# A change to a kernel

A Trainium2 kernel in raw Bass. Each change is traced through the code before it is run; then its result is given, and at the end why.

## The inputs

From the reference program:

~~~python
D_MODEL = 1024
BATCH = 1
SEQ = 1024
DEPTH = 1
CHUNK = 64
N_META = 16
SSD_PAD = (-N_META) % CHUNK
D_MIX = 2 * D_MODEL
D_A = D_MIX // 4
D_B = D_MIX // 2
D_C = D_MIX // 4
CONV_A_K = 3
SSM_HEAD_DIM = 64
SSM_HEADS = D_B // SSM_HEAD_DIM
SSM_GROUPS = 2
SSM_HPG = SSM_HEADS // SSM_GROUPS
SSM_STATE = 128
SSM_CONV_K = 4
CONF_K = 31
NORM_EPS = 1e-6
LN_EPS = 1e-5
IN_SIZES = [D_A, D_A, D_A, D_A,
            D_B, D_B, SSM_GROUPS * SSM_STATE, SSM_GROUPS * SSM_STATE, SSM_HEADS,
            D_C, D_C, D_C]
N_IN = int(sum(IN_SIZES))
IN_SPLITS = [int(v) for v in np.cumsum(IN_SIZES)[:-1]]
kernel_name = "hybrid_conv_ssd_conformer_trunk"
_drawn_inputs = setup_inputs
def setup_inputs(seed: int = 0) -> dict:
    key = jax.random.key(seed)
    ks = jax.random.split(key, 20)
    f32 = jnp.float32
    x = jax.random.normal(ks[0], (BATCH, SEQ, D_MODEL), f32)
    meta = jax.random.normal(ks[1], (N_META, D_MODEL), f32)
    pre_g = 1.0 + 0.05 * jax.random.normal(ks[2], (DEPTH, D_MODEL), f32)
    post_g = 1.0 + 0.05 * jax.random.normal(ks[3], (DEPTH, D_MODEL), f32)
    w_in = jax.random.normal(ks[4], (DEPTH, D_MODEL, N_IN), f32) * D_MODEL ** -0.5
    w_out = jax.random.normal(ks[5], (DEPTH, D_MIX, D_MODEL), f32) * D_MIX ** -0.5
    conv_a_w = jax.random.normal(ks[6], (DEPTH, CONV_A_K, D_A), f32) * CONV_A_K ** -0.5
    n_xbc = D_B + 2 * SSM_GROUPS * SSM_STATE
    ssm_conv_w = jax.random.normal(ks[7], (DEPTH, SSM_CONV_K, n_xbc), f32) * SSM_CONV_K ** -0.5
    ssm_conv_b = 0.02 * jax.random.normal(ks[8], (DEPTH, n_xbc), f32)
    dt0 = jnp.exp(jax.random.uniform(ks[9], (DEPTH, SSM_HEADS), f32, math.log(1e-3), math.log(1e-1)))
    dt_bias = dt0 + jnp.log(-jnp.expm1(-dt0))
    a_log = jnp.log(jax.random.uniform(ks[10], (DEPTH, SSM_HEADS), f32, 1.0, 16.0))
    d_skip = 1.0 + 0.1 * jax.random.normal(ks[11], (DEPTH, SSM_HEADS), f32)
    ssm_norm_g = 1.0 + 0.05 * jax.random.normal(ks[12], (DEPTH, D_B), f32)
    conf_conv_w = jax.random.normal(ks[13], (DEPTH, CONF_K, D_C), f32) * CONF_K ** -0.5
    conf_conv_b = 0.02 * jax.random.normal(ks[14], (DEPTH, D_C), f32)
    conf_ln_g = 1.0 + 0.05 * jax.random.normal(ks[15], (DEPTH, D_C), f32)
    conf_ln_b = 0.02 * jax.random.normal(ks[16], (DEPTH, D_C), f32)
    return {"x": x, "meta": meta, "pre_g": pre_g, "post_g": post_g, "w_in": w_in, "w_out": w_out,
            "conv_a_w": conv_a_w, "ssm_conv_w": ssm_conv_w, "ssm_conv_b": ssm_conv_b,
            "dt_bias": dt_bias, "a_log": a_log, "d_skip": d_skip, "ssm_norm_g": ssm_norm_g,
            "conf_conv_w": conf_conv_w, "conf_conv_b": conf_conv_b,
            "conf_ln_g": conf_ln_g, "conf_ln_b": conf_ln_b}
def setup_inputs(seed=0):
    import zlib
    import numpy as np
    out = dict(_drawn_inputs(seed))
    spreads = {}
    factors = {'ssm_conv_b': 3.322,
     'conf_conv_b': 8.0,
     'conf_ln_g': 5.828,
     'conf_ln_b': 27.045,
     'ssm_norm_g': 3.367}
    for name, (base, spread) in spreads.items():
        noise = np.random.default_rng([zlib.crc32(name.encode()), seed]).standard_normal(out[name].shape)
        drawn = base * np.exp(spread * noise) if base else spread * noise
        out[name] = __import__('jax').numpy.asarray(drawn.astype(out[name].dtype))
    for name, factor in factors.items():
        out[name] = (out[name] * factor).astype(out[name].dtype)
    return out
~~~

## The kernel

This version passes the check below. Parts that the changes do not touch are left out, as marked.

~~~python
from contextlib import ExitStack
import concourse.bass as bass
from concourse import mybir
ALU = mybir.AluOpType
ACT = mybir.ActivationFunctionType
F32 = mybir.dt.float32
F32R = mybir.dt.float32r
P = 128
D = 1024
META = 16
SEQ = 1024
L = META + SEQ
KD = D // P
TOK = SEQ // P
D_A = D_C = 512
D_B = 1024
N_A, N_B, N_C = D_A // P, D_B // P, D_C // P
N_Y = N_A + N_B + N_C
HEADS, HD = 16, 64
GROUPS = 2
HPG = HEADS // GROUPS
GT = N_B // GROUPS
KA, KS, KC = 3, 4, 31
HALF = 512
NORM_EPS, LN_EPS = 1e-6, 1e-5
FULL = [(0, 348), (348, 346), (694, 346)]
REAL = [(META, HALF), (META + HALF, HALF)]
CREDIT = 1
class Phase:
    def __init__(self, before, rounds, slots, chunks, banks=None):
        self.rounds, self.slots, self.chunks = rounds, slots, chunks
        self.tile0 = before.tile0 + before.rounds * len(before.slots) if before else 0
        self.chunk0 = before.chunk0 + before.rounds * before.per_round if before else 0
# ... lines 34 to 36 left out
    def tile(self, i, p):
        return self.tile0 + i * len(self.slots) + p
    def chunk(self, i, q):
        return self.chunk0 + i * self.per_round + q
    def first(self, p):
        return sum(map(len, self.chunks[:p]))
# ... lines 43 to 45 left out
PH_FIRST = Phase(None, 1, [0, 1, 2], [FULL] * 3)
PH_XC = Phase(PH_FIRST, 3, [0, 1, 2, 0, 1], [FULL] * 5)
PH_X3 = Phase(PH_XC, 1, [0, 1, 2], [FULL] * 3)
PH_AS = Phase(PH_X3, 4, [0, 1, 0, 1], [FULL, FULL, REAL, REAL], [0, 1, 2, 0, 1, 2, 0, 1, 2, 3])
# ... lines 50 to 52 left out
BY_TOKEN = (6, 7)
# ... lines 54 to 56 left out
PRM = {}
# ... lines 58 to 60 left out
    PRM[_name] = (sum(n for _, n in PRM.values()), _n)
N_PRM = sum(n for _, n in PRM.values())
def hybrid_mixer_kernel(nc, xT, x, w_tiles, params, post_g, acum_dram, out):
    ctx = ExitStack()
    BASE = 288
    def at(name, offset, shape, dtype=F32):
        return nc.alloc_sbuf_tensor_at(name, shape, dtype, offset=4 * (BASE + offset))
    h_hi = at("h_hi", 0, [P, KD, L], F32R)
# ... lines 69 to 76 stand in the diff
    lo_a = at("lo_a", YA, [P, N_A, SEQ], F32R)
    lo_b = at("lo_b", XBC, [P, N_B, L], F32R)
    lo_c = at("lo_c", YC, [P, N_C, SEQ], F32R)
# ... lines 80 to 82 left out
    w_raw = at("w_raw", o, [P, 3, 1024])
    w_lo = at("w_lo", o, [P, 3, 1024], F32R)
    w_hi = at("w_hi", o + 3072, [P, 3, 1024], F32R)
# ... lines 86 to 92 stand in the diff
                        ("credits", [P, 16])]:
        n = 1
        for s in shape[1:]:
# ... lines 96 to 98 left out
    ones_d, ones_c, ones, tri, ident, mask4 = (small[n] for n in ("ones_d", "ones_c", "ones", "tri", "ident", "mask4"))
    prm, cur_ssm, cur_conf, cur_a = (small[n] for n in ("prm", "cur_ssm", "cur_conf", "cur_a"))
    dts, cur_dt, a_neg, dt_dec, r_b, ssq, ssq0, r_out, r_in, r_c, credits = (
        small[n] for n in ("dts", "cur_dt", "a_neg", "dt_dec", "r_b", "ssq", "ssq0", "r_out", "r_in", "r_c", "credits"))
    W = o
    x_in = at("x_in", KD * L, [P, KD, L])
# ... lines 105 to 121 stand in the diff
    ea = at("ea", W + 4096, [P, N_B, P])
    xd = [at("xd0", W + 5120, [P, HPG, HD]), at("xd1", W + 8368, [P, HPG, HD])]
    xdd = [at("xdd0", W + 5632, [P, HPG, HD]), at("xdd1", W + 8880, [P, HPG, HD])]
# ... lines 125 to 127 left out
    ytmp = at("ytmp", W + 9392, [P, GT, P])
# ... lines 129 to 131 left out
    sqs = at("sqs", W + 3072, [P, SEQ])
    csq = at("csq", W + 4096, [P, N_C, SEQ])
    diag_c = at("diag_c", W + 8192, [P, TOK, P])
# ... lines 135 to 144 stand in the diff
        return ctx.enter_context(nc.semaphore(name))
    prm_in, w_in = sem("prm_in"), [sem(f"w_in{s}") for s in range(3)]
    xch_in = [sem(f"xch_in{n}") for n in range(3)]
    consts = sem("consts")
    sq_done, stat_done, sd_done, diag_done, rbc_done, hn_done, hhi_done, h_ready = map(
        sem, ("sq_done", "stat_done", "sd_done", "diag_done", "rbc_done", "hn_done", "hhi_done", "h_ready"))
    whi_done, wlo_done = sem("whi_done"), sem("wlo_done")
    in_done, in_evac = sem("in_done"), sem("in_evac")
    dve_step = sem("dve_step")
    dtT_done, dt_abs, dt_act, sp_abs, dt_den, dt_ready = map(
# ... lines 155 to 161 stand in the diff
    turn_done, bcb_done, xd_done, m_done, scan_done, y_done, st_done = map(
        sem, ("turn_done", "bcb_done", "xd_done", "m_done", "scan_done", "y_done", "st_done"))
    au_done, aconv_done, ab_done, ya_done = map(sem, ("au_done", "aconv_done", "ab_done", "ya_done"))
    cmean_done, cmid_done, csq_done, cvar_done, csd_done, cdiag_done, crbc_done, cnorm_done, csilu_done, yc_done = map(
        sem, ("cmean_done", "cmid_done", "csq_done", "cvar_done", "csd_done", "cdiag_done", "crbc_done",
              "cnorm_done", "csilu_done", "yc_done"))
    zb_done, sqs_done, bms_done, bsd_done, rb_done = map(sem, ("zb_done", "sqs_done", "bms_done", "bsd_done", "rb_done"))
    yhi_done, ylo_done, out_done, pass_done, part_done, sum_done = map(
        sem, ("yhi_done", "ylo_done", "out_done", "pass_done", "part_done", "sum_done"))
    ssq_done, ssq0_done, osd_done, x_tm_in, pg_in, scaled_done, fin_done, saved = (
        sem("ssq_done"), sem("ssq0_done"), sem("osd_done"), [sem("x_tm_in0"), sem("x_tm_in1")], sem("pg_in"),
# ... lines 173 to 191 left out
    def _(eng):
        def load_w(slot, tile):
            src = w_tiles[tile] if isinstance(tile, int) else w_tiles[bass.ds(tile, 1)].rearrange("o p n -> p (o n)")
# ... lines 195 to 200 left out
        def next_w(ph, i, p):
            eng.wait_ge(in_done, ph.chunk(i, ph.first(p)))
            last = p + 1 == len(ph.slots)
# ... lines 204 to 212 left out
        eng.dma_start(acum_dram, acum_rows[:]).then_inc(rows_saved, 16)
        eng.wait_ge(rows_saved, 16)
        eng.wait_ge(scan_done, CREDIT)
        def load_decays(m):
            for g in range(GROUPS):
# ... lines 218 to 223 stand in the diff
                eng.dma_start(ea[HD * h:HD * (h + 1)], src.partition_broadcast(HD)).then_inc(ea_in, 16)
        with eng.Fori(0, PH_AS.rounds) as j:
            load_decays(j * 2)
# ... lines 227 to 275 left out
        eng.affine_select(out=ident[:], in_=ident[:], compare_op=ALU.not_equal, fill=1.0, base=0,
                          pattern=[[-1, P]], channel_multiplier=1).then_inc(consts, 1)
        eng.affine_select(out=tri[:], in_=tri[:], compare_op=ALU.is_ge, fill=0.0, base=0,
                          pattern=[[1, P]], channel_multiplier=-1).then_inc(consts, 1)
        eng.affine_select(out=mask4[:, 2:4, :], in_=mask4[:, 2:4, :], compare_op=ALU.is_ge, fill=0.0, base=0,
                          pattern=[[0, 2], [1, P]], channel_multiplier=-1).then_inc(consts, 1)
    @block.scalar
    def _(eng):
# ... lines 284 to 287 left out
        def split_next(ph, i, p):
            if p + 1 < len(ph.slots):
                split_w(ph.slots[p + 1], ph.loads(i, p + 1))
            else:
                split_w(0, ph.loads0[0] + (i + 1) * ph.slots.count(0) + 1)
        def evac(ph, i, q, dst, func=ACT.Copy, rows=P, bias=0.0):
            p = next(p for p in range(len(ph.slots) - 1, -1, -1) if q >= ph.first(p))
            a, w = ph.chunks[p][q - ph.first(p)]
            eng.wait_ge(in_done, ph.chunk(i, q) + 1)
            act(dst, ps[0:rows, ph.banks[q], 0:w], func, bias=bias).then_inc(in_evac, 1)
# ... lines 298 to 303 left out
        def rms(n):
            eng.wait_ge(stat_done, n + 1)
            act(r_in[:, 3 * n:3 * n + 3], ps[:, bO, 3 * n:3 * n + 3], ACT.Sqrt, bias=prm_col("norm_eps")).then_inc(sd_done, 1)
        def head_in(n):
            a, w = FULL[n]
            eng.wait_ge(hn_done, n + 1)
            act(h_hi[:, :, a:a + w], x_in[:, :, a:a + w], ACT.Copy).then_inc(hhi_done, 1)
        def first_out(n):
            a, w = FULL[n]
# ... lines 313 to 319 stand in the diff
        split_w(0, 1)
        rms(0)
        squares(1)
# ... lines 323 to 333 left out
        split_w(0, 2)
        eng.wait_ge(dt_abs, 1)
        act(sp[1][:], sp[0][:], ACT.Abs).then_inc(sp_abs, 1)
# ... lines 337 to 386 stand in the diff
                    act(e[g][:], e[g][:], ACT.Exp).then_inc(exp_done, 1)
            def exp_off(m):
# ... lines 389 to 395 stand in the diff
                a, w = FULL[q]
                lo, s = max(a, META - PAD_A), META - PAD_A
                eng.wait_ge(in_done, ph.chunk(j, q) + 1)
                act(t1[:, lo - s:a + w - s], ps[:, ph.banks[q], lo - a:w], ACT.Copy).then_inc(in_evac, 1)
                if q == 1:
                    exps(m)
            exp_off(m)
            split_next(ph, j, 1)
            eng.wait_ge(ab_done, CREDIT + j)
# ... lines 405 to 412 stand in the diff
                a, w = REAL[q]
                evac(ph, j, 6 + q, t2[:, a:a + w])
                if q == 0:
# ... lines 416 to 499 left out
    def _(eng):
        mm = eng.matmul
# ... lines 502 to 509 left out
        def chunk(ph, i, p, q, bank, a, w):
            if q == ph.first(p):
                eng.wait_ge(wlo_done, ph.tile(i, p) + 1)
            eng.wait_ge(in_evac, ph.chunk(i, q) - 2)
            products(ph.slots[p], bank, a, w)
        def tile(ph, i, p, between=()):
            for n, (a, w) in enumerate(ph.chunks[p]):
                q = ph.first(p) + n
                chunk(ph, i, p, q, ph.banks[q], a, w)
                if n < len(between) and between[n]:
                    between[n]()
# ... lines 521 to 528 left out
        def spread(n):
            eng.wait_ge(diag_done, n + 1)
            for c, a in enumerate(stat_tokens(0, FULL[n][1])):
                last = mm(ps[:, 4 + n, a:a + P], ones[:], diag_in[:, c, :], start=True, stop=True)
            last.then_inc(rbc_done, 1)
        def first(n, p):
            eng.wait_ge(h_ready, n + 1)
            if n == 0:
                eng.wait_ge(wlo_done, p + 1)
            else:
                eng.wait_ge(in_evac, 3 * n + p - 2)
            products(p, p, *FULL[n])
# ... lines 541 to 552 left out
        eng.wait_ge(in_evac, 8)
        eng.transpose(ps[0:META, bO, 0:HEADS], dt_cm[:, 0:META], ident[0:HEADS, 0:HEADS])
        for m in range(TOK):
            last = eng.transpose(ps[:, bO, HEADS * (m + 1):HEADS * (m + 2)], dt_cm[:, META + m * P:META + (m + 1) * P],
                                 ident[0:HEADS, 0:HEADS])
        last.then_inc(dtT_done, 1)
# ... lines 559 to 597 stand in the diff
                last.then_inc(turn_done, 1)
            def scan(m, g):
                eng.wait_ge(m_done, m * GROUPS + g + 1)
                eng.wait_ge(y_done, CREDIT + m * GROUPS + g)
# ... lines 602 to 604 left out
                if g == 0:
                    eng.wait_ge(bcb_done, m + 1)
                eng.wait_ge(st_done, m * GROUPS + g + 1)
                for t in range(GT):
                    mm(ps[:, bO, P * t:P * (t + 1)],
                       state[:, HPG * g + 2 * t:HPG * g + 2 * t + 2, :].rearrange("p h d -> p (h d)"),
                       bc_st[:, 2 + g, :], start=True, stop=True)
# ... lines 612 to 622 stand in the diff
            for n in range(N_C):
                last = mm(ps[:, bX + h, :], ones_c[:], y_c[:, n, HALF * h:HALF * (h + 1)], start=(n == 0), stop=(n == N_C - 1))
        last.then_inc(cmean_done, 1)
        tile(PH_Z0, 0, 0)
        tile(PH_Z0, 0, 1)
        eng.wait_ge(csq_done, N_C)
        for t in range(TOK):
            for n in range(N_C):
                last = mm(ps[:, bX, t:t + 1], csq[:, n, P * t:P * (t + 1)], ones_c[:, 0:1], start=(n == 0), stop=(n == N_C - 1))
        last.then_inc(cvar_done, 1)
        tile(PH_Z0, 0, 2)
        eng.wait_ge(cdiag_done, 1)
        for h in range(2):
            last = mm(ps[:, bY + h, :], ones[:], diag_c[:, 4 * h:4 * h + 4, :].rearrange("p t l -> p (t l)"), start=True, stop=True)
# ... lines 637 to 641 left out
        for t in range(TOK):
            last = mm(ps[:, bX, t:t + 1], sqs[:, P * t:P * (t + 1)], ones_d[:, 0:1], start=True, stop=True)
# ... lines 644 to 646 left out
        with eng.Fori(0, 2) as h:
# ... lines 648 to 654 left out
            for n in range(BY_TOKEN[0]):
                eng.wait_ge(wlo_done, PH_OUT.tile(h, n) + 1)
                for kk in range(2):
                    opens, closes = (n, kk) in ((0, 0), (4, 0)), (n, kk) == (3, 1)
                    eng.wait_ge(ylo_done, 2 * n + kk + 1)
                    for t in range(TOK):
# ... lines 661 to 667 left out
                        last = out_products(n, kk, t, opens, closes)
# ... lines 669 to 674 left out
            for t in range(TOK):
                for n in BY_TOKEN:
                    for kk in range(2):
                        last = out_products(n, kk, t, closes=(n, kk) == (BY_TOKEN[1], 1))
                last.then_inc(pass_done, 1)
    @block.vector
    def _(eng):
        class Steps:
            def __init__(self):
                self.done, self.i, self.per, self.n = 0, None, 0, 0
            def enter(self, i, per):
                self.done, self.i, self.per, self.n = self.done + self.n, i, per, 0
# ... lines 687 to 707 stand in the diff
            eng.wait_ge(sd_done, n + 1)
            step(eng.reciprocal(r, r))
# ... lines 710 to 712 left out
            eng.tensor_tensor(diag_in[:], ident[:].unsqueeze(1).broadcast_to([P, 3, P]),
                              r.unsqueeze(2).broadcast_to([P, 3, P]), ALU.mult).then_inc(diag_done, 1)
        def normal(n):
            a, w = FULL[n]
            eng.wait_ge(rbc_done, n + 1)
            for k in range(KD):
                last = eng.scalar_tensor_tensor(x_in[:, k, a:a + w], x_in[:, k, a:a + w], prm_col("pre_g", k), ps[:, 4 + n, 0:w],
# ... lines 720 to 735 left out
        rest_w(2, 2)
        rest_in(1)
# ... lines 738 to 753 stand in the diff
        eng.tensor_copy(sp[0][:, HEADS:NDT], ps[:, bO, HEADS:NDT]).then_inc(dt_abs, 1)
        eng.wait_ge(dt_abs, 1)
# ... lines 756 to 774 left out
        step(eng.scalar_tensor_tensor(dt_all, sp[3][:], 2.0, sp[5][:], ALU.mult, ALU.add))
        after()
# ... lines 777 to 838 stand in the diff
        step(eng.tensor_copy(flat[3], ps[:, bX, 256:256 + NDT]))
# ... lines 840 to 863 stand in the diff
            m = j * 2
            def segs(m, g):
                eng.wait_ge(e_in[g], m * 16 + 16)
                for h in range(HPG):
                    ins = eng.tensor_scalar(e[g][:, h, :], e[g][:, h, :], cur_dt[:, 1, HPG * g + h:HPG * g + h + 1], 0.0,
                                            ALU.subtract, ALU.min)
# ... lines 870 to 878 stand in the diff
                eng.wait_ge(xd_done, CREDIT + m * GROUPS + g + 1)
                step(eng.tensor_tensor(xdd[g][:], xd[g][:], cur_dt[:, 2, hs].unsqueeze(2).broadcast_to([P, HPG, HD]), ALU.mult))
                eng.wait_ge(exp_done, m * GROUPS + g + 1)
                eng.wait_ge(bcb_done, m + 1)
                eng.tensor_tensor(e[g][:], e[g][:], b_cb[:, 2 + g, :].unsqueeze(1).broadcast_to([P, HPG, P]), ALU.mult).then_inc(m_done, 1)
            def current(m):
                eng.wait_ge(st_done, m * GROUPS + 1)
                step(eng.tensor_copy(cur_dt[:], dts[:, :, bass.ds(m + 1, 1), :].rearrange("p a o h -> p a (o h)")))
                after()
            def finish(m, g):
                eng.wait_ge(scan_done, CREDIT + m * GROUPS + g + 1)
# ... lines 890 to 895 left out
                step(eng.tensor_tensor(ytmp[:], ytmp[:], ps[:, bY, :].rearrange("p (t l) -> p t l", t=GT), ALU.add))
                eng.tensor_tensor(st, st, ps[:, bS, :].rearrange("p (h d) -> p h d", d=HD), ALU.add).then_inc(st_done, 1)
# ... lines 898 to 912 stand in the diff
            current(m + 1)
            segs(m + 1, 0)
            segs(m + 1, 1)
            rest_next(ph, j, 2)
            step(eng.tensor_copy(cur_a[:, 0:KA], prm[:, bass.ds(j * KA + PRM["conv_a"][0], KA)]))
            eng.wait_ge(in_evac, ph.chunk(j, 6))
            s = META - PAD_A
# ... lines 920 to 925 stand in the diff
            step(eng.tensor_scalar(ya, t1[:, 0:SEQ], cur_a[:, 0:1], None, ALU.mult))
            after()
            step(eng.scalar_tensor_tensor(ya, t1[:, 1:1 + SEQ], cur_a[:, 1:2], ya, ALU.mult, ALU.add))
            after()
            eng.scalar_tensor_tensor(ya, t1[:, 2:2 + SEQ], cur_a[:, 2:3], ya, ALU.mult, ALU.add).then_inc(aconv_done, 1)
            rest_next(ph, j, 3)
# ... lines 932 to 937 stand in the diff
            eng.wait_ge(ab_done, CREDIT + j + 1)
            eng.tensor_tensor(ya, ya, t1[:, 0:SEQ], ALU.mult).then_inc(ya_done, 1)
        steps.leave(PH_AS.rounds)
        eng.wait_ge(cmean_done, 1)
        for n in range(N_C):
            eng.tensor_tensor(y_c[:, n, :], y_c[:, n, :], banks(bX, 2), ALU.subtract).then_inc(cmid_done, 1)
# ... lines 944 to 1055 left out
        at, n = PRM[name]
# ... lines 1057 to 1063 left out
    at = PRM["gain"][0] + N_A
# ... lines 1065 to 1080 left out
~~~

## The check

Each version is built for the chip and then run in the instruction-level simulator with its race detector on. The run must end, and the outputs must be finite and agree with the reference within bounds. A version can fail by a data race, a semaphore race, a deadlock, NaN or inf, wrong values, a read of memory that it has not written, or a refusal by the build. The simulator fills memory that was never written with NaN and refuses most reads of bytes that still belong to an earlier tile.

## Change 1, to the kernel above

~~~diff
--- before.py
+++ after.py
@@ -69,8 +69,14 @@
     h_lo = at("h_lo", KD * L, [P, KD, L], F32R)
     y_hi = at("y_hi", 0, [P, N_Y, SEQ], F32R)
     o = 2 * KD * L
-    YA, XBC = o, o + N_A * SEQ
+    PAD_C = KC - 1 - META
+    U_STRIDE = (PAD_C + L + 7) // 8 * 8
+    U_BEFORE = 3 * U_STRIDE - 3 * SEQ
+    U = o
+    YA = U + U_BEFORE
+    XBC = U + 4 * U_STRIDE
     YC = XBC + 12 * L
+    u4 = at("u4", U, [P, 4 * U_STRIDE])
     y_a = at("y_a", YA, [P, N_A, SEQ])
     xbc = at("xbc", XBC, [P, 12, L])
     y_c = at("y_c", YC, [P, N_C, SEQ])
@@ -86,7 +92,7 @@
     o += 6144
     small = {}
     for name, shape in [("ones_d", [P, P]), ("ones_c", [P, P]), ("ones", [P, P]), ("tri", [P, P]), ("ident", [P, P]),
-                        ("mask4", [P, 4, P]), ("prm", [P, N_PRM]), ("cur_ssm", [P, 8]), ("cur_conf", [P, KC + 1]),
+                        ("mask4", [P, 4, P]), ("prm", [P, N_PRM]), ("cur_ssm", [P, 3 * (KS + 1)]), ("cur_conf", [P, KC + 1]),
                         ("cur_a", [P, 4]), ("dts", [P, 4, TOK + 1, HEADS]), ("cur_dt", [P, 4, HEADS]),
                         ("a_neg", [P, HEADS]), ("dt_dec", [P, HEADS]), ("r_b", [P, TOK]), ("ssq", [P, 2 * TOK]),
                         ("ssq0", [P, TOK]), ("r_out", [P, TOK]), ("r_in", [P, 9]), ("r_c", [P, TOK]),
@@ -105,17 +111,16 @@
     sq_in = at("sq_in", 0, [P, KD, L])
     diag_in = at("diag_in", W + 8384, [P, 3, P])
     dt_cm = at("dt_cm", W + 9088, [HEADS, L])
-    acum_rows = at("acum_rows", W, [HEADS, SEQ])
+    acum_rows = at("acum_rows", W + 8368, [HEADS, SEQ])
     NDT = (TOK + 1) * HEADS
     sp = [at(f"sp{n}", W + 10144 + NDT * n, [P, NDT]) for n in range(6)]
-    xr = [at(f"xr{b}", W + 1048 * b, [P, KS - 1 + L]) for b in range(2)]
-    acc = [at(f"acc{b}", W + 2096 + 1040 * b, [P, L]) for b in range(2)]
-    PAD_C = KC - 1 - META
-    UC = [W + 4176, W + 8368]
-    uc2 = at("uc", UC[0], [P, UC[1] - UC[0] + PAD_C + L])
-    sg = at("sg", W + 5232, [P, L])
+    xr = [at(f"xr{b}", W + 1048 * b, [P, KS - 1 + L]) for b in range(3)]
+    acc = [at(f"acc{b}", W + 3144 + 1040 * b, [P, L]) for b in range(3)]
+    sg = at("sg", W + 6272, [P, L])
+    odd = at("odd", W + 7312, [P, SEQ])
+    b_meta = at("b_meta", W + 6272, [META, GROUPS, P])
+    xdt0 = at("xdt0", W + 7312, [META, HEADS, HD])
     e = [at(f"e{g}", W + 1024 * g, [P, HPG, P]) for g in range(2)]
-    xdt0 = at("xdt0", W + 1024, [META, HEADS, HD])
     xs_st = at("xs_st", W + 2048, [P, N_B, P])
     bc_st = at("bc_st", W + 3072, [P, 4, P])
     b_cb = at("b_cb", W + 3584, [P, 4, P])
@@ -135,10 +140,10 @@
     ob = at("ob", W, [P, TOK, D])
     branches = [at(f"branches{b}", W + 8192 + 512 * b, [P, HALF]) for b in range(2)]
     junk = at("junk", W + 9216, [P, HALF])
-    pg = at("pg", W + 10240, [P, D])
+    pg = at("pg", W + 9728, [P, D])
     x_tm = at("x_tm", N_A * SEQ, [P, TOK, D])
     ps = ctx.enter_context(nc.psum_tensor("ps", [P, 8, HALF], F32))
-    bX, bS, bY, bO = 4, 5, 6, 7
+    bB, bX, bS, bY, bO = 3, 4, 5, 6, 7
     def prm_col(name, j=0, n=1):
         return prm[:, PRM[name][0] + j:PRM[name][0] + j + n]
     def sem(name):
@@ -155,7 +160,7 @@
         sem, ("dtT_done", "dt_abs", "dt_act", "sp_abs", "dt_den", "dt_ready"))
     cum_done, cum_copied, diff_done, dec_done, cumT_done, rows_ready, rows_saved = map(
         sem, ("cum_done", "cum_copied", "diff_done", "dec_done", "cumT_done", "rows_ready", "rows_saved"))
-    metaT_done, meta_ready = map(sem, ("metaT_done", "meta_ready"))
+    meta_ready = sem("meta_ready")
     ssm_conv, ssm_silu, u_done, conf_done = map(sem, ("ssm_conv", "ssm_silu", "u_done", "conf_done"))
     e_in, ea_in = [sem("e_in0"), sem("e_in1")], sem("ea_in")
     staged, seg_done, exp_done, ea_exp = map(sem, ("staged", "seg_done", "exp_done", "ea_exp"))
@@ -218,6 +223,7 @@
                 eng.wait_ge(scan_done, CREDIT + m * GROUPS)
                 src = acum_dram[HPG * g:HPG * (g + 1), bass.ds(m * P, P)]
                 eng.dma_start(e[g][:], src.partition_broadcast(P)).then_inc(e_in[g], 16)
+            eng.wait_ge(ssm_silu, CREDIT + 12)
             eng.wait_ge(y_done, CREDIT + m * GROUPS)
             for h in range(2):
                 src = acum_dram[h:HEADS:2, bass.ds(m * P, P)]
@@ -313,7 +319,7 @@
             for p, (dst, func, rows, bias) in enumerate([
                     (sg[:, a:a + w], ACT.Sigmoid, P, 0.0),
                     (dt_cm[:, a:a + w], ACT.Identity, HEADS, prm[0:HEADS, PRM["dt_bias"][0]:PRM["dt_bias"][0] + 1]),
-                    (uc2[:, PAD_C + a:PAD_C + a + w], ACT.Copy, P, 0.0)]):
+                    (u4[:, PAD_C + a:PAD_C + a + w], ACT.Copy, P, 0.0)]):
                 eng.wait_ge(in_done, 3 * n + p + 1)
                 act(dst, ps[0:rows, p, 0:w], func, bias=bias).then_inc(in_evac, 1)
         squares(0)
@@ -337,50 +343,47 @@
         eng.wait_ge(sp_abs, 1)
         act(sp[2][:], sp[1][:], ACT.Exp, scale=-1.0).then_inc(dt_act, 1)
         act(a_neg[:], prm_col("a_log", 0, HEADS), ACT.Exp).then_inc(dt_act, 1)
-        def gate_tile(ph, i, p, n):
-            split_next(ph, i, p)
-            eng.wait_ge(u_done, n)
+        def ssm_tile(ph, i, r, n, between=None):
+            split_next(ph, i, n)
+            eng.wait_ge(ssm_conv, CREDIT + 3 * r)
             for q, (a, w) in enumerate(FULL):
-                evac(ph, i, ph.first(p) + q, sg[:, a:a + w], ACT.Sigmoid)
-        def value_tile(ph, i, p, n, where):
-            split_next(ph, i, p)
-            for q, (a, w) in enumerate(FULL):
-                evac(ph, i, ph.first(p) + q, uc2[:, bass.ds(where + (PAD_C + a), w)])
-        def ssm_tile(ph, i, r, n):
-            split_next(ph, i, n)
-            eng.wait_ge(ssm_conv, CREDIT + 3 * r + (1 if n == 2 else 0))
-            for q, (a, w) in enumerate(FULL):
-                evac(ph, i, 3 * n + q, xr[n % 2][:, KS - 1 + a:KS - 1 + a + w])
+                evac(ph, i, 3 * n + q, xr[n][:, KS - 1 + a:KS - 1 + a + w])
+                if q == 0 and between:
+                    between()
         def ssm_act(r, n):
             eng.wait_ge(ssm_conv, CREDIT + 3 * r + n + 1)
-            act(xbc[:, bass.ds(3 * r + n, 1), :].rearrange("p o l -> p (o l)"), acc[n % 2][:], ACT.Silu).then_inc(ssm_silu, 1)
+            act(xbc[:, bass.ds(3 * r + n, 1), :].rearrange("p o l -> p (o l)"), acc[n][:], ACT.Silu).then_inc(ssm_silu, 1)
         with eng.Fori(0, PH_XC.rounds) as i:
-            ssm_tile(PH_XC, i, i, 0)
-            ssm_tile(PH_XC, i, i, 1)
-            ssm_act(i, 0)
-            ssm_tile(PH_XC, i, i, 2)
+            ph = PH_XC
+            ssm_tile(ph, i, i, 0)
+            ssm_tile(ph, i, i, 1)
+            ssm_tile(ph, i, i, 2, lambda: ssm_act(i, 0))
             ssm_act(i, 1)
-            gate_tile(PH_XC, i, 3, i + 1)
-            ssm_act(i, 2)
-            eng.wait_ge(conf_done, CREDIT + i)
-            value_tile(PH_XC, i, 4, i + 1, ((i + 1) % 2) * (UC[1] - UC[0]))
+            split_next(ph, i, 3)
+            eng.wait_ge(u_done, i + 1)
+            for q, (a, w) in enumerate(FULL):
+                evac(ph, i, 9 + q, sg[:, a:a + w], ACT.Sigmoid)
+            split_next(ph, i, 4)
+            for q, (a, w) in enumerate(FULL):
+                evac(ph, i, 12 + q, u4[:, bass.ds((i + 1) * U_STRIDE + (PAD_C + a), w)])
+                if q == 0:
+                    ssm_act(i, 2)
         ssm_tile(PH_X3, 0, 3, 0)
-        ssm_tile(PH_X3, 0, 3, 1)
-        ssm_act(3, 0)
-        ssm_tile(PH_X3, 0, 3, 2)
-        ssm_act(3, 1)
-        ssm_act(3, 2)
         eng.wait_ge(diff_done, 1)
         act(dts[:, 2], dts[:, 2], ACT.Exp).then_inc(dec_done, 1)
         act(dts[:, 3], dts[:, 3], ACT.Exp).then_inc(dec_done, 1)
+        ssm_tile(PH_X3, 0, 3, 1, lambda: ssm_act(3, 0))
+        ssm_tile(PH_X3, 0, 3, 2, lambda: ssm_act(3, 1))
+        ssm_act(3, 2)
         eng.wait_ge(ssm_silu, CREDIT + 12)
         with eng.Fori(0, PH_AS.rounds) as j:
             ph = PH_AS
-            def stage(m):
+            def stage_x(m):
+                eng.wait_ge(turn_done, CREDIT + m * GROUPS)
+                act(xs_st[:], xbc[:, 0:N_B, bass.ds(m * P + META, P)], ACT.Copy).then_inc(staged, 1)
+            def stage_bc(m):
                 eng.wait_ge(scan_done, CREDIT + m * GROUPS)
-                eng.wait_ge(y_done, CREDIT + m * GROUPS)
                 act(bc_st[:], xbc[:, N_B:12, bass.ds(m * P + META, P)], ACT.Copy).then_inc(staged, 1)
-                act(xs_st[:], xbc[:, 0:N_B, bass.ds(m * P + META, P)], ACT.Copy).then_inc(staged, 1)
             def exps(m):
                 for g in range(GROUPS):
                     eng.wait_ge(seg_done, m * GROUPS + g + 1)
@@ -389,7 +392,8 @@
                 eng.wait_ge(ea_in, (m + 1) * 32)
                 act(ea[:], ea[:], ACT.Exp).then_inc(ea_exp, 1)
             m = j * 2
-            stage(m)
+            stage_x(m)
+            stage_bc(m)
             split_next(ph, j, 0)
             eng.wait_ge(ya_done, CREDIT + j)
             for q in range(3):
@@ -405,8 +409,10 @@
             for q in range(3):
                 a, w = FULL[q]
                 evac(ph, j, 3 + q, t2[:, a:a + w])
+                if q == 0:
+                    stage_x(m + 1)
                 if q == 1:
-                    stage(m + 1)
+                    stage_bc(m + 1)
             split_next(ph, j, 2)
             eng.wait_ge(au_done, j + 1)
             for q in range(2):
@@ -559,39 +565,44 @@
         with eng.Fori(0, PH_XC.rounds) as i:
             for p in range(5):
                 tile(PH_XC, i, p)
-        for p in range(3):
-            tile(PH_X3, 0, p)
-        eng.wait_ge(dt_ready, 1)
-        mm(ps[:, bX, 0:NDT], tri[:], sp[3][:], start=True, stop=True)
-        mm(ps[:, bX, 256:256 + NDT], ones[:], sp[3][:], start=True, stop=True).then_inc(cum_done, 1)
-        eng.wait_ge(ssm_silu, CREDIT + 12)
-        for g in range(GROUPS):
-            eng.transpose(ps[0:META, bO, P * g:P * (g + 1)], xbc[:, N_B + g, 0:META], ident[:])
-        for t in range(GT):
-            last = eng.transpose(ps[0:META, 3, P * t:P * (t + 1)], xbc[:, t, 0:META], ident[:])
-        eng.wait_ge(cum_copied, 1)
-        for m in range(TOK):
-            last = eng.transpose(ps[0:HEADS, bS + m // 4, P * (m % 4):P * (m % 4 + 1)], dts[:, 1, m + 1, :], ident[:])
-        last.then_inc(cumT_done, 1)
-        eng.wait_ge(diff_done, 1)
-        for t in range(GT):
-            last = eng.transpose(ps[0:META, bX, P * t:P * (t + 1)], xbc[:, GT + t, 0:META], ident[:])
-        last.then_inc(metaT_done, 1)
-        eng.wait_ge(meta_ready, 1)
+        def cumulate():
+            eng.wait_ge(dt_ready, 1)
+            mm(ps[:, bX, 0:NDT], tri[:], sp[3][:], start=True, stop=True)
+            mm(ps[:, bX, 256:256 + NDT], ones[:], sp[3][:], start=True, stop=True).then_inc(cum_done, 1)
+        def turn_cumulated():
+            eng.wait_ge(cum_copied, 1)
+            for m in range(TOK):
+                last = eng.transpose(ps[0:HEADS, bS + m // 4, P * (m % 4):P * (m % 4 + 1)], dts[:, 1, m + 1, :], ident[:])
+            last.then_inc(cumT_done, 1)
+        def turn_meta():
+            eng.wait_ge(ssm_silu, CREDIT + N_B + GROUPS)
+            eng.wait_ge(diff_done, 1)
+            for g in range(GROUPS):
+                eng.transpose(ps[0:META, bO, P * g:P * (g + 1)], xbc[:, N_B + g, 0:META], ident[:])
+            for t in range(N_B):
+                last = eng.transpose(ps[0:META, bB + t // GT, P * (t % GT):P * (t % GT + 1)], xbc[:, t, 0:META], ident[:])
+            last.then_inc(turn_done, 1)
+        tile(PH_X3, 0, 0, [cumulate, turn_cumulated])
+        tile(PH_X3, 0, 1)
+        tile(PH_X3, 0, 2, [turn_meta])
+        eng.wait_ge(meta_ready, 1 + GROUPS)
         eng.wait_ge(rows_ready, 1)
         for g in range(GROUPS):
-            last = mm(ps[:, bS + g, :], b_cb[0:META, g, :], xdt0[:, HPG * g:HPG * (g + 1), :].rearrange("p h d -> p (h d)"),
+            last = mm(ps[:, bS + g, :], b_meta[:, g, :], xdt0[:, HPG * g:HPG * (g + 1), :].rearrange("p h d -> p (h d)"),
                       start=True, stop=True)
         last.then_inc(scan_done, 1)
         with eng.Fori(0, PH_AS.rounds) as j:
-            def turn(m, g):
+            def turn(m, g, first=False):
                 if g == 0:
                     eng.wait_ge(staged, 2 * m + 2)
-                    eng.wait_ge(st_done, m * GROUPS + 1)
+                    if first:
+                        eng.wait_ge(in_evac, PH_AS.chunk(j, 0))
+                    else:
+                        eng.wait_ge(bcb_done, m)
                     for b in range(GROUPS):
-                        eng.transpose(ps[:, bS, P * b:P * (b + 1)], bc_st[:, b, :], ident[:])
+                        eng.transpose(ps[:, bB, P * b:P * (b + 1)], bc_st[:, b, :], ident[:])
                     for b in range(GROUPS):
-                        last = mm(ps[:, bS, P * (2 + b):P * (3 + b)], bc_st[:, b, :], bc_st[:, 2 + b, :], start=True, stop=True)
+                        mm(ps[:, bB, P * (2 + b):P * (3 + b)], bc_st[:, b, :], bc_st[:, 2 + b, :], start=True, stop=True)
                 eng.wait_ge(xd_done, CREDIT + m * GROUPS + g)
                 for t in range(GT):
                     last = eng.transpose(ps[:, bX, P * t:P * (t + 1)], xs_st[:, GT * g + t, :], ident[:])
@@ -612,11 +623,11 @@
                 mm(ps[:, bS, :], b_cb[:, g, :], xdd[g][:].rearrange("p h d -> p (h d)"),
                    start=True, stop=True).then_inc(scan_done, 1)
             m = j * 2
-            tile(PH_AS, j, 0, [lambda: turn(m, 0), lambda: turn(m, 1), None])
+            tile(PH_AS, j, 0, [lambda: turn(m, 0, True), lambda: turn(m, 1), None])
             tile(PH_AS, j, 1, [lambda: scan(m, 0), lambda: scan(m, 1), lambda: turn(m + 1, 0)])
             tile(PH_AS, j, 2, [lambda: turn(m + 1, 1), None])
             tile(PH_AS, j, 3, [lambda: scan(m + 1, 0), lambda: scan(m + 1, 1)])
-        eng.wait_ge(conf_done, CREDIT + N_C)
+        eng.wait_ge(conf_done, 3 + PH_AS.rounds)
         eng.wait_ge(st_done, 2 * TOK + 1)
         eng.wait_ge(y_done, CREDIT + 2 * TOK)
         for h in range(2):
@@ -687,21 +698,21 @@
             def leave(self, rounds):
                 assert self.n == self.per, (self.n, self.per)
                 self.done, self.i, self.n = self.done + rounds * self.per, None, 0
-            def value(self):
-                v = self.done + self.n
+            def value(self, n=None):
+                v = self.done + (self.n if n is None else n)
                 return v if self.i is None else self.i * self.per + v
         steps = Steps()
         def step(ins):
             ins.then_inc(dve_step, 1)
             steps.n += 1
-        def after():
-            eng.wait_ge(dve_step, steps.value())
+        def after(n=None):
+            eng.wait_ge(dve_step, steps.value(n))
         def rest_w(slot, tile):
             eng.wait_ge(whi_done, tile + 1)
             eng.tensor_tensor(w_lo[:, slot, :], w_raw[:, slot, :], w_hi[:, slot, :].bitcast(F32), ALU.subtract).then_inc(wlo_done, 1)
         def rest_next(ph, i, p):
             rest_w(ph.slots[p + 1] if p + 1 < len(ph.slots) else 0, ph.tile(i, p + 1))
-        for n, s in enumerate((y_done, xd_done, ssm_conv, conf_done, ya_done, ab_done, zb_done, sum_done)):
+        for n, s in enumerate((y_done, xd_done, ssm_conv, ya_done, ab_done, zb_done, sum_done)):
             eng.memset(credits[:, n:n + 1], 0.0).then_inc(s, 1)
         def inverse(n):
             r = r_in[:, 3 * n:3 * n + 3]
@@ -738,16 +749,17 @@
         inverse(2)
         normal(2)
         rest_in(2)
-        for b in range(2):
+        for b in range(3):
             step(eng.memset(xr[b][:, 0:KS - 1], 0.0))
-            step(eng.memset(uc2[:, UC[b] - UC[0]:UC[b] - UC[0] + PAD_C], 0.0))
-        def gated(evacuated, n, buf):
+        for n in range(N_C):
+            step(eng.memset(u4[:, U_STRIDE * n:U_STRIDE * n + PAD_C], 0.0))
+        def gated(evacuated, n):
             eng.wait_ge(in_evac, evacuated)
-            u = uc2[:, bass.ds(buf + PAD_C, L)]
+            u = u4[:, bass.ds(n * U_STRIDE + PAD_C, L)]
             eng.tensor_tensor(u, u, sg[:], ALU.mult).then_inc(u_done, 1)
             eng.wait_ge(u_done, n + 1)
         rest_w(0, PH_XC.tile0)
-        gated(PH_XC.chunk0, 0, 0)
+        gated(PH_XC.chunk0, 0)
         eng.wait_ge(dtT_done, 1)
         eng.wait_ge(consts, 10)
         step(eng.tensor_copy(sp[0][0:META, 0:HEADS], ps[0:META, bO, 0:HEADS]))
@@ -777,62 +789,85 @@
         eng.wait_ge(dt_act, 2)
         eng.scalar_tensor_tensor(sp[3][:].rearrange("p (c h) -> p c h", h=HEADS), dts[:, 0], -1.0,
                                  a_neg[:].unsqueeze(1).broadcast_to([P, TOK + 1, HEADS]), ALU.mult, ALU.mult).then_inc(dt_ready, 1)
-        def conf_start(r):
-            step(eng.tensor_copy(cur_conf[:], prm[:, bass.ds(r * (KC + 1) + PRM["conf_w"][0], KC + 1)]))
-        def conf_taps(r, k0, k1):
-            dst = y_c[:, bass.ds(r, 1), :].rearrange("p o l -> p (o l)")
-            buf = (r % 2) * (UC[1] - UC[0])
-            for k in range(k0, k1):
-                src = uc2[:, bass.ds(buf + k, SEQ)]
-                after()
-                if k == 0:
-                    step(eng.tensor_scalar(dst, src, cur_conf[:, 0:1], cur_conf[:, KC:KC + 1], ALU.mult, ALU.add))
-                elif k < KC - 1:
-                    step(eng.scalar_tensor_tensor(dst, src, cur_conf[:, k:k + 1], dst, ALU.mult, ALU.add))
-                else:
-                    eng.scalar_tensor_tensor(dst, src, cur_conf[:, k:k + 1], dst, ALU.mult, ALU.add).then_inc(conf_done, 1)
-        def ssm_taps(ph, i, r, n):
-            step(eng.tensor_copy(cur_ssm[:, 0:KS + 1], prm[:, bass.ds(r * (3 * (KS + 1)) + (PRM["ssm_w"][0] + n * (KS + 1)), KS + 1)]))
+        XC_TAPS = 28
+        AS_TAPS = (KC - 3) // PH_AS.rounds
+        conf_at = [0, 0, 0, 0]
+        def conf_tap(i, k, conf_w):
+            dst = odd[:] if k % 2 else y_c[:, bass.ds(i, 1), :].rearrange("p o l -> p (o l)")
+            src = u4[:, bass.ds(i * U_STRIDE + k, SEQ)]
+            after(conf_at[k % 2])
+            if k == 0:
+                step(eng.tensor_scalar(dst, src, conf_w[:, 0:1], conf_w[:, KC:KC + 1], ALU.mult, ALU.add))
+            elif k == 1:
+                step(eng.tensor_scalar(dst, src, conf_w[:, 1:2], None, ALU.mult))
+            else:
+                step(eng.scalar_tensor_tensor(dst, src, conf_w[:, k:k + 1], dst, ALU.mult, ALU.add))
+            conf_at[k % 2] = steps.n
+        def late_tap(r, k):
+            w = prm_col("conf_w", r * (KC + 1), KC + 1)
+            dst, src = y_c[:, r, :], u4[:, U_STRIDE * r + k:U_STRIDE * r + k + SEQ]
+            after(conf_at[r])
+            if k == 0:
+                ins = eng.tensor_scalar(dst, src, w[:, 0:1], w[:, KC:KC + 1], ALU.mult, ALU.add)
+            else:
+                ins = eng.scalar_tensor_tensor(dst, src, w[:, k:k + 1], dst, ALU.mult, ALU.add)
+            if k == KC - 1:
+                ins.then_inc(conf_done, 1)
+            else:
+                step(ins)
+                conf_at[r] = steps.n
+        ssm_at = [0]
+        def ssm_start(ph, i, r, n):
             eng.wait_ge(in_evac, ph.chunk(i, 3 * n + 3))
-            eng.wait_ge(ssm_silu, CREDIT + 3 * r + (1 if n == 2 else 0))
-            src, dst = xr[n % 2], acc[n % 2][:]
-            after()
-            step(eng.tensor_scalar(dst, src[:, 0:L], cur_ssm[:, 0:1], cur_ssm[:, KS:KS + 1], ALU.mult, ALU.add))
-            for k in range(1, KS - 1):
-                after()
-                step(eng.scalar_tensor_tensor(dst, src[:, k:k + L], cur_ssm[:, k:k + 1], dst, ALU.mult, ALU.add))
-            after()
-            eng.scalar_tensor_tensor(dst, src[:, KS - 1:KS - 1 + L], cur_ssm[:, KS - 1:KS], dst, ALU.mult, ALU.add).then_inc(ssm_conv, 1)
-        XC_STEPS = 1 + (KC - 1) + 3 * KS
+            eng.wait_ge(ssm_silu, CREDIT + 3 * r)
+        def ssm_tap(n, k, ssm_w):
+            dst, src, w = acc[n][:], xr[n][:, k:k + L], ssm_w[:, n * (KS + 1):(n + 1) * (KS + 1)]
+            after(ssm_at[0])
+            if k == 0:
+                step(eng.tensor_scalar(dst, src, w[:, 0:1], w[:, KS:KS + 1], ALU.mult, ALU.add))
+            elif k < KS - 1:
+                step(eng.scalar_tensor_tensor(dst, src, w[:, k:k + 1], dst, ALU.mult, ALU.add))
+            else:
+                eng.scalar_tensor_tensor(dst, src, w[:, k:k + 1], dst, ALU.mult, ALU.add).then_inc(ssm_conv, 1)
+            ssm_at[0] = steps.n
+        XC_STEPS = 3 + XC_TAPS + 3 * (KS - 1)
         with eng.Fori(0, PH_XC.rounds) as i:
             steps.enter(i, XC_STEPS)
             ph = PH_XC
+            step(eng.tensor_copy(cur_conf[:], prm[:, bass.ds(i * (KC + 1) + PRM["conf_w"][0], KC + 1)]))
+            eng.wait_ge(ssm_conv, CREDIT + 3 * i)
+            step(eng.tensor_copy(cur_ssm[:], prm[:, bass.ds(i * (3 * (KS + 1)) + PRM["ssm_w"][0], 3 * (KS + 1))]))
+            conf_at[0:2] = [steps.n, steps.n]
+            ssm_at[0] = steps.n
+            for k in range(0, 3):
+                conf_tap(i, k, cur_conf)
             rest_next(ph, i, 0)
-            conf_start(i)
-            conf_taps(i, 0, 8)
-            rest_next(ph, i, 1)
-            ssm_taps(ph, i, i, 0)
-            conf_taps(i, 8, 15)
-            rest_next(ph, i, 2)
-            ssm_taps(ph, i, i, 1)
-            conf_taps(i, 15, 22)
-            rest_next(ph, i, 3)
-            ssm_taps(ph, i, i, 2)
-            conf_taps(i, 22, KC)
+            for k in range(3, 8):
+                conf_tap(i, k, cur_conf)
+            for n in range(3):
+                ssm_start(ph, i, i, n)
+                for k in range(KS):
+                    ssm_tap(n, k, cur_ssm)
+                    conf_tap(i, 8 + KS * n + k, cur_conf)
+                    if k == 1:
+                        rest_next(ph, i, n + 1)
+            for k in range(20, 24):
+                conf_tap(i, k, cur_conf)
             rest_next(ph, i, 4)
-            gated(ph.chunk(i, 15), i + 1, ((i + 1) % 2) * (UC[1] - UC[0]))
+            for k in range(24, XC_TAPS):
+                conf_tap(i, k, cur_conf)
+            after()
+            yc = y_c[:, bass.ds(i, 1), :].rearrange("p o l -> p (o l)")
+            step(eng.tensor_tensor(yc, yc, odd[:], ALU.add))
+            gated(ph.chunk(i, 15), i + 1)
         steps.leave(PH_XC.rounds)
+        conf_at[:], ssm_at[0] = [steps.n] * N_C, steps.n
+        ssm_w = prm_col("ssm_w", 9 * (KS + 1), 3 * (KS + 1))
         ph = PH_X3
+        for k in range(2):
+            late_tap(3, k)
+            late_tap(k, XC_TAPS)
         rest_next(ph, 0, 0)
-        conf_start(3)
-        conf_taps(3, 0, 8)
-        rest_next(ph, 0, 1)
-        ssm_taps(ph, 0, 3, 0)
-        conf_taps(3, 8, 15)
-        rest_next(ph, 0, 2)
-        ssm_taps(ph, 0, 3, 1)
-        conf_taps(3, 15, 19)
-        ssm_taps(ph, 0, 3, 2)
         eng.wait_ge(cum_done, 1)
         flat = [dts[:, n].rearrange("p c h -> p (c h)") for n in range(4)]
         eng.tensor_copy(flat[1], ps[:, bX, 0:NDT]).then_inc(cum_copied, 1)
@@ -840,24 +875,37 @@
         eng.wait_ge(cum_copied, 1)
         after()
         eng.tensor_tensor(flat[2], flat[3], flat[1], ALU.subtract).then_inc(diff_done, 1)
+        late_tap(3, 2)
+        late_tap(2, XC_TAPS)
         eng.wait_ge(cumT_done, 1)
         eng.tensor_copy(acum_rows[:], ps[0:HEADS, bS:bS + 2, :].rearrange("p b c -> p (b c)")).then_inc(rows_ready, 1)
         eng.wait_ge(dec_done, 2)
         step(eng.tensor_tensor(dt_dec[0:META, :], dts[0:META, 0, 0, :], dts[0:META, 2, 0, :], ALU.mult))
-        eng.wait_ge(metaT_done, 1)
-        step(eng.tensor_copy(b_cb[0:META, 0:2, :].rearrange("p g n -> p (g n)"), ps[0:META, bO, 0:2 * P]))
-        after()
-        for g, b in enumerate((3, bX)):
-            ins = eng.tensor_tensor(xdt0[:, HPG * g:HPG * (g + 1), :], ps[0:META, b, :].rearrange("p (h d) -> p h d", d=HD),
-                                    dt_dec[0:META, HPG * g:HPG * (g + 1)].unsqueeze(2).broadcast_to([META, HPG, HD]), ALU.mult)
-            if g:
-                ins.then_inc(meta_ready, 1)
-            else:
-                step(ins)
+        ssm_start(ph, 0, 3, 0)
+        for k in range(KS):
+            ssm_tap(0, k, ssm_w)
+            if k < 3:
+                late_tap(k, XC_TAPS + 1)
+            if k == 1:
+                rest_next(ph, 0, 1)
+        ssm_start(ph, 0, 3, 1)
+        for k in range(KS):
+            ssm_tap(1, k, ssm_w)
+            if k < 3:
+                late_tap(k, XC_TAPS + 2)
+        eng.wait_ge(turn_done, CREDIT)
+        eng.tensor_copy(b_meta[:].rearrange("p g n -> p (g n)"), ps[0:META, bO, 0:2 * P]).then_inc(meta_ready, 1)
+        for g in range(GROUPS):
+            eng.tensor_tensor(xdt0[:, HPG * g:HPG * (g + 1), :], ps[0:META, bB + g, :].rearrange("p (h d) -> p h d", d=HD),
+                              dt_dec[0:META, HPG * g:HPG * (g + 1)].unsqueeze(2).broadcast_to([META, HPG, HD]),
+                              ALU.mult).then_inc(meta_ready, 1)
+        rest_next(ph, 0, 2)
+        ssm_start(ph, 0, 3, 2)
+        for k in range(KS):
+            ssm_tap(2, k, ssm_w)
         eng.wait_ge(scan_done, CREDIT)
         eng.tensor_copy(state[:].rearrange("p h d -> p (h d)"), banks(bS, 2)).then_inc(st_done, 1)
-        conf_taps(3, 19, KC)
-        AS_STEPS = 2 * (1 + GROUPS * (1 + 3)) + 1 + (KA - 1)
+        AS_STEPS = 2 * (1 + GROUPS * (1 + 3)) + 1 + (KA - 1) + 1 + (AS_TAPS - 1)
         with eng.Fori(0, PH_AS.rounds) as j:
             steps.enter(j, AS_STEPS)
             ph = PH_AS
@@ -870,9 +918,9 @@
                 ins.then_inc(seg_done, 1)
             def prepare(m, g):
                 if g == 0:
-                    eng.wait_ge(turn_done, m * GROUPS + 1)
-                    eng.tensor_tensor(b_cb[:], ps[:, bS, :].rearrange("p (a c) -> p a c", a=4), mask4[:], ALU.mult).then_inc(bcb_done, 1)
-                eng.wait_ge(turn_done, m * GROUPS + g + 1)
+                    eng.wait_ge(turn_done, CREDIT + m * GROUPS + 1)
+                    eng.tensor_tensor(b_cb[:], ps[:, bB, :].rearrange("p (a c) -> p a c", a=4), mask4[:], ALU.mult).then_inc(bcb_done, 1)
+                eng.wait_ge(turn_done, CREDIT + m * GROUPS + g + 1)
                 hs = slice(HPG * g, HPG * (g + 1))
                 eng.tensor_tensor(xd[g][:], ps[:, bX, :].rearrange("p (h d) -> p h d", d=HD),
                                   cur_dt[:, 0, hs].unsqueeze(2).broadcast_to([P, HPG, HD]), ALU.mult).then_inc(xd_done, 1)
@@ -898,15 +946,31 @@
                 after()
                 for t in range(GT):
                     dst = xbc[:, GT * g + t, bass.ds(m * P + META, P)]
-                    ins = eng.scalar_tensor_tensor(dst, xs_st[:, GT * g + t, :], prm_col("d_skip", GT * g + t), ytmp[:, t, :],
+                    ins = eng.scalar_tensor_tensor(dst, dst, prm_col("d_skip", GT * g + t), ytmp[:, t, :],
                                                    ALU.mult, ALU.add)
                 ins.then_inc(y_done, 1)
+            def last_conf(k0, k1):
+                dst = y_c[:, 3, :]
+                for k in range(k0, k1):
+                    if k == 0:
+                        step(eng.tensor_copy(cur_conf[:, 0:AS_TAPS], prm[:, bass.ds(j * AS_TAPS + (PRM["conf_w"][0] + 3 * (KC + 1) + 3), AS_TAPS)]))
+                        eng.wait_ge(conf_done, j + 3)
+                        conf_at[3] = steps.n
+                    after(conf_at[3])
+                    ins = eng.scalar_tensor_tensor(dst, u4[:, bass.ds(j * AS_TAPS + (3 * U_STRIDE + 3 + k), SEQ)],
+                                                   cur_conf[:, k:k + 1], dst, ALU.mult, ALU.add)
+                    if k == AS_TAPS - 1:
+                        ins.then_inc(conf_done, 1)
+                    else:
+                        step(ins)
+                        conf_at[3] = steps.n
             current(m)
             segs(m, 0)
             segs(m, 1)
             rest_next(ph, j, 0)
             prepare(m, 0)
             prepare(m, 1)
+            last_conf(0, 2)
             rest_next(ph, j, 1)
             finish(m, 0)
             finish(m, 1)
@@ -920,6 +984,7 @@
             eng.tensor_tensor(t1[:, 0:PAD_A + SEQ], t1[:, 0:PAD_A + SEQ], t2[:, s:L], ALU.mult).then_inc(au_done, 1)
             prepare(m + 1, 0)
             prepare(m + 1, 1)
+            last_conf(2, 4)
             ya = y_a[:, bass.ds(j, 1), :].rearrange("p o l -> p (o l)")
             eng.wait_ge(au_done, j + 1)
             after()
@@ -932,6 +997,7 @@
             eng.wait_ge(in_evac, ph.chunk(j, 8))
             eng.wait_ge(aconv_done, j + 1)
             eng.tensor_tensor(ya, ya, t2[:, META:L], ALU.mult).then_inc(ab_done, 1)
+            last_conf(4, AS_TAPS)
             finish(m + 1, 0)
             finish(m + 1, 1)
             eng.wait_ge(in_evac, ph.chunk(j, 10))
~~~

### Trace

1. Hunks in order.
- Layout: `u4` gets four rows of `U_STRIDE` words; `YA` becomes `U + U_BEFORE`; `XBC`, and everything after it, moves up.
- `cur_ssm` grows from 8 to 15 words.
- Scratch: `acum_rows` moves; `xr` and `acc` go to three buffers; `sg`, `odd`, `b_meta`, `xdt0` get new places.
- `pg` moves down 512 words; `bB` = bank 3 is named.
- `metaT_done` is dropped.
- Sync: the `ea` load gains a wait on `ssm_silu`.
- Scalar: first evacuation goes to `u4`; the XC and X3 loops are rewritten; `stage` splits into `stage_x` and `stage_bc`.
- Tensor: X3 interleaves `cumulate`, `turn_cumulated`, `turn_meta`; `turn` moves from `bS` to `bB`; the `conf_done` target is 7.
- Vector: `after(n)`, a dropped `conf_done` credit, `xr`/`u4` pads, new tap helpers, the XC and X3 bodies, `prepare` on `bB`, `finish` in place, and `last_conf` in three places.

2. Layout numbers. `PAD_C` = 31-1-16 = 14. `U_STRIDE` = (14+1040+7)//8*8 = 1056. `U_BEFORE` = 3168-3072 = 96. `u4` row r covers U+1056r to U+1056r+1056. `y_a` row j covers U+96+1024j, 1024 long: row 0 is U+96..1120, row 2 is U+2144..3168, row 3 is U+3168..4192. `XBC` starts at U+4224, clear of both. Rows 0 to 2 of `y_a` stop exactly where `u4` row 3 begins; row 3 lies on `u4` row 3. Whether that matters depends on when row 3 is last read as `u4`; step 9 takes it up. Growth is 128 words plus about 8, while the last printed scratch end falls from W+11264 (`pg`) to W+11008 (`sp`), so no space sum is needed.

3. Scratch overlays. `xr` ends at W+3139, `acc` at W+6264, `sg` at W+7312, `odd` at W+8336, `acum_rows` at W+9392. Can `e` (W..2048, over `xr0` and `xr1`) land while `xr1` is read? Its DMA waits `scan_done` 1, which needs `meta_ready` 3; the vector issues those after the taps of n=1, and the queue is strict FIFO by the Trainium skill's ScalarE/VectorE rule. `ea` (W+4096..5120) lies over `acc0` and `acc1`; the added `eng.wait_ge(ssm_silu, CREDIT + 12)` closes it. `xs_st` and `bc_st` come after scalar's own wait for the same count. `xdt0` over `odd`: the late taps' `after(...)` waits for the last `odd` read. The places of `t1`, `t2` and `state` are left out.

4. XC steps. The count is 2 copies + 28 taps + 1 add + 9 SSM steps = 40, and `XC_STEPS` = 3+28+9 = 40. Round i=0: taps 0 and 1 wait for both copies; tap 2 waits for tap 0's count; even taps chain on `y_c`, odd taps on `odd`. The final `after()` precedes the add. In i=1 and i=2, `cur_conf` is rewritten after that full wait, and `cur_ssm` after `ssm_conv` CREDIT+3i. `u4` row i+1 is evacuated by scalar and multiplied in `gated`, which waits `u_done`. `xr[n]` is refilled only after `ssm_conv` CREDIT+3r, `acc[n]` after `ssm_silu` CREDIT+3r. Buffers hold.

5. X3 progress. PE runs chunk 0, `cumulate`, chunk 1, then waits `cum_copied`. Vector gives it after `rest_next(ph, 0, 0)`, whose split scalar issues first. Scalar evacuates chunks 0 to 2, then waits `diff_done`, which vector gives before waiting `dec_done`. `turn_meta` waits `ssm_silu` 11, met by `ssm_act(3, 0)` inside tile 1, and reads only `xbc` rows 0 to 9. No cycle. `conf_done`: three late taps give 3; `last_conf` waits j+3 for 3, 4, 5, 6; PE waits 7.

6. Bank 3. Chunk 9 of AS also uses bank 3. It follows `scan(m + 1, 0)`, which waits `bcb_done` m+2, so the vector's read of `bB` is over. The next `turn(m, 0, True)` waits `in_evac` at `chunk(j, 0)`, so chunk 9 is evacuated. `turn(m+1, 0)` waits `bcb_done` m+1. For j=0, `meta_ready` 3 closes the meta reads. Bank conflict ruled out here.

7. Staging. `stage_x(m)` waits `turn_done` 1+2m, the extra 1 coming from `turn_meta`; PE is now the only reader of `xs_st`, since `finish` reads `dst` itself, which holds the same silu values until overwritten in place. `stage_bc(m)` waits every earlier scan. `turn` waits `staged` 2m+2. `prepare` adds CREDIT to match. These counts agree.

8. AS steps: `AS_TAPS` = 28/4 = 7; `last_conf` adds one copy and six steps, the seventh tap counting `conf_done`. `AS_STEPS` adds 1 + 6. Taps covered: 3 + 7j + k, from 3 to 30. Arithmetic of coverage is right.

9. Back to step 2: is `u4` row 3 still read once `y_a` row 3 is written? Vector order in a round: `last_conf(2, 4)`, then `ya` = `y_a` row j written by `tensor_scalar`, two `scalar_tensor_tensor`, then `eng.tensor_tensor(ya, ya, t2[:, META:L], ALU.mult).then_inc(ab_done, 1)`, and straight after it `last_conf(4, AS_TAPS)`. At j=0, `ya` is U+96..1120 and tap k=4 reads U+3168+7 on: disjoint. At j=2, `ya` ends at U+3168 and the reads start at U+3168+21: disjoint. At j=3, `ya` is U+3168..4192, and k=4 reads from U+3168+3+4+21 = U+3196 to U+4220. The overlap is 996 words.

10. Does a wait order those two? The tap's only wait is `after(conf_at[3])`, the `dve_step` count reached at tap k=3, before any `ya` write of this round. `aconv_done` j+1 covers the convolution but not the multiply. The multiply counts `ab_done`, and the first wait for that, `CREDIT + j + 1`, comes after both `finish` calls. So the tap reads bytes that the preceding vector instruction is writing, with no semaphore between. The Trainium skill's VectorE page states that the drain does not make a same-engine read after write safe. Even in perfect order, taps 28 to 30 of `y_c` row 3 would use gated convolution data in place of `u`, so the values would be wrong as well.

11. Ranking. Steps 3 to 8 close. The overlap at j=3 occurs on every schedule. The unordered read of the multiply's output is met when tap k=4 issues, during the run. With the race detector on, the forecast is a data race on the bytes shared by `y_a` row 3 and `u4` row 3, with wrong values behind it.

Verdict before the run: it fails with a data race (chance of passing: 4 in 100).

### Result

The version failed with a data race.

~~~text
RaceCondition: Single-core race (core 0)
READ(u4_52) without proper synchronization with prior op WRITE(y_a_53) which is DVE instruction #628, but this READ is only synchronized with DVE instructions through #626.
Prior Instruction I-4330 : DVE TensorTensor wait:S[aconv_done]>=R[DVE_tmp_4301] out=[dt.float32@y_a_53_set:R[DVE_tmp_4311][[4096, 128], [1, 1024]]] in=[dt.float32@y_a_53_set:R[DVE_tmp_4311][[4096, 128], [1, 1024]], dt.float32@t2_117_set+16:[[1040, 128], [1, 1024]]] op=AluOpType.mult  update:S[ab_done]++1
Current Instruction I-4332 : DVE TensorScalarPtr out=[dt.float32@y_c_55_set+3072:[[4096, 128], [1, 1024]]] in=[dt.float32@u4_52_set:R[DVE_tmp_4337][[4224, 128], [1, 1024]], dt.float32@cur_conf_72_set+4:[[32, 128], [1, 1]], dt.float32@y_c_55_set+3072:[[4096, 128], [1, 1024]]] op0=AluOpType.mult reverse0=False op1=AluOpType.add reverse1=False apply_transpose=False is_tensor_scalar_addr=False is_scalar_tensor_tensor=True is_tensor_tensor_scan=False negate_second_output=False  update:S[dve_step]++1
~~~

## Trying a fix

Steps 9 and 10 found this: I-4330, DVE #628, is the `ab_done` multiply writing `y_a`; I-4332 is tap k=4 (`cur_conf` +4), synchronized only through #626. All row 3 taps must precede this round's first `ya` write, ordered by `conf_done`; waiting on `ab_done` would leave wrong sums.

~~~diff
--- before.py
+++ after.py
@@ -985,5 +985,6 @@
             prepare(m + 1, 0)
             prepare(m + 1, 1)
-            last_conf(2, 4)
+            last_conf(2, AS_TAPS)
+            eng.wait_ge(conf_done, j + 4)
             ya = y_a[:, bass.ds(j, 1), :].rearrange("p o l -> p (o l)")
             eng.wait_ge(au_done, j + 1)
@@ -998,5 +999,4 @@
             eng.wait_ge(aconv_done, j + 1)
             eng.tensor_tensor(ya, ya, t2[:, META:L], ALU.mult).then_inc(ab_done, 1)
-            last_conf(4, AS_TAPS)
             finish(m + 1, 0)
             finish(m + 1, 1)
~~~

All seven taps of a round now issue before `ya` is written, and `conf_done` reaches 3 + (j + 1) with the last one, so the wait for j + 4 is met by earlier work on the same queue and orders the final `u4` read. `AS_STEPS` and the target 7 stay. The risk is a later fault that this race hid, such as `pg` at W+9728, which overlaps `ytmp` up to W+9904 and whose load is left out. Chance of passing: 85 in 100.

The patched version passed the check.

The run confirms that issuing all seven taps before the `ya` writes, with the wait for `conf_done` j + 4, ends the race and gives right values; the patched version was not run on a chip. No run tested the added wait apart from the move. The patch cures the fault. It gives up the place of the last three taps between the `ab_done` multiply and `finish(m + 1, 0)`. The `pg` overlap named in the forecast caused no failure here.

## Why change 1 failed

The deciding rule comes from the message, and the Trainium skill's VectorE page agrees: the drain does not make a same-engine read after write safe. Before the change the convolution read its input from `uc2`, in scratch, and finished its taps before the `PH_AS` loop, so no `ya` write could meet it. A chip would be harmed: even in perfect order the taps would read overwritten `u` (not run).

The trace in hindsight. The forecast of the trace was right, and by the real cause. Step 10 decided it, on the overlap found in step 9; both hold.

Step 10 also named wrong values for those taps. The patched version lacks that fault, because all taps are read before `ya` is written. Step 3 closed `e` over `xr1` by queue order up to the instructions that `meta_ready` counts, with the waits for `meta_ready` and `scan_done` behind them, and noted that the places of `t1`, `t2` and `state` are left out.

To carry over. When a change overlays one buffer on another whose rows die at different rounds, compute both ranges for every round, and check that the last read of the old data is ordered before the first write of the new data on the same bytes. On VectorE, a read that follows that engine's own write of shared bytes needs a wait or an explicit drain between them, and a wait alone does not bring back data that the write replaced.
